# A change to a kernel

A Trainium2 kernel in raw Bass. Each change is traced through the code before it is run; then its result is given, and at the end why.

## The inputs

From the reference program:

~~~python
D_MODEL = 1024
BATCH = 1
SEQ = 512
DEPTH = 2
CHUNK = 64
N_MIXERS = 2
HEAD_SIZE = 64
N_HEADS = D_MODEL // HEAD_SIZE
D_FF = 4 * D_MODEL
CONV_WIDTH = 3
D_DECAY_LORA = 64
D_AAA_LORA = 64
D_MV_LORA = 32
D_GATE_LORA = 160
N_CONV_LAYERS = (DEPTH + 1) // 2
N_RWKV_LAYERS = DEPTH // 2
N_VRES = max(N_RWKV_LAYERS - 1, 0)
N_MOD = 6
NORM_EPS = 1e-6
GN_EPS = 64e-5
DEPTH_2 = 1
N_MEM = 256
RET_HEADS = 4
RET_DV = D_MODEL // 2 // RET_HEADS
RET_DK = RET_DV // 2
RET_QK_W = RET_HEADS * RET_DK
RET_V_W = RET_HEADS * RET_DV
DIFF_HEADS = 4
DIFF_DH = D_MODEL // 2 // DIFF_HEADS // 2
DIFF_DV = 2 * DIFF_DH
DIFF_QK_W = DIFF_HEADS * 2 * DIFF_DH
DIFF_V_W = DIFF_HEADS * DIFF_DV
MIX_W = RET_V_W + DIFF_V_W
IN_COLS = 2 * RET_QK_W + 2 * RET_V_W + 2 * DIFF_QK_W + DIFF_V_W
XATTN_HEADS = 4
XATTN_DH = D_MODEL // XATTN_HEADS
D_FF_2 = ((8 * D_MODEL // 3 + 127) // 128) * 128
RET_CHUNK = 128
Q_BLOCK = 128
ROPE_BASE = 10000.0
EPS = 1e-6
_drawn_inputs = setup_inputs
def setup_inputs(seed=0):
    out = dict(first_inputs(seed))
    for name, value in second_inputs(seed + 1).items():
        if name != "x":
            out[name + "_2"] = value
    return out
def setup_inputs(seed=0):
    import zlib
    import numpy as np
    out = dict(_drawn_inputs(seed))
    spreads = {}
    factors = {'rw_w1': 8.0,
     'rw_w2': 8.0,
     'rw_a0': 6.881,
     'rw_a1': 6.792,
     'rw_a2': 6.791,
     'rw_k_k': 2.892,
     'rw_ln_w': 6.559,
     'rw_ln_b': 8.0,
     'ffn1_norm_2': 6.202,
     'mix_norm_2': 3.218,
     'ret_out_norm_2': 8.0,
     'diff_lq1_2': 4.721,
     'diff_lk1_2': 8.0,
     'diff_out_norm_2': 25.355,
     'xattn_norm_2': 8.0,
     'mem_norm_2': 8.0,
     'ffn2_norm_2': 21.338,
     'final_norm_2': 8.016}
    for name, (base, spread) in spreads.items():
        noise = np.random.default_rng([zlib.crc32(name.encode()), seed]).standard_normal(out[name].shape)
        drawn = base * np.exp(spread * noise) if base else spread * noise
        out[name] = __import__('jax').numpy.asarray(drawn.astype(out[name].dtype))
    for name, factor in factors.items():
        out[name] = (out[name] * factor).astype(out[name].dtype)
    return out
~~~

## The kernel

This version passes the check below. Parts that the changes do not touch are left out, as marked.

~~~python
from contextlib import ExitStack
import math
from concourse import mybir
F32 = mybir.dt.float32
F32R = mybir.dt.float32r
U32 = mybir.dt.uint32
ALU = mybir.AluOpType
ACT = mybir.ActivationFunctionType
AX = mybir.AxisListType.X
MUL, ADD, SUB, MAXO = ALU.mult, ALU.add, ALU.subtract, ALU.max
VECS = ["g00", "g01", "g10", "g11", "final_g", "cw0", "cw1", "cw2",
        "mu0", "mu1", "mu2", "mu3", "mu4", "mu5", "w0", "a0", "k_k", "k_a", "r_k", "ln_w", "ln_b",
# ... lines 13 to 73 left out
    def up(self, sem, *events, by=1):
        self.count[sem] += by
        for e in events:
            self.value[e] = (self.sems[sem], self.count[sem])
        return self.sems[sem], by
    def at(self, *event):
        return self.value[event] if self.counted else (None, 0)
# ... lines 81 to 84 left out
    def wait_ge(self, sem, value):
        if self.eng is not None and self.passed.get(sem.name, 0) < value:
            self.passed[sem.name] = value
            self.eng.wait_ge(sem, value)
class Counted:
    def then_inc(self, sem, by):
        return self
# ... lines 92 to 96 left out
class Banks:
    def __init__(self):
        self.place = {}
        self.again()
    def again(self):
        self.turn = 0
        self.before = {}
        self.held = set()
    def take(self, key, hold=False):
        while self.turn in self.held:
            self.turn = (self.turn + 1) % 8
        b = self.turn
        self.turn = (b + 1) % 8
        if hold:
            self.held.add(b)
        earlier, self.before[b], self.place[key] = self.before.get(b), key, b
        return b, earlier
    def take_two(self, key, hold=False):
# ... lines 115 to 117 left out
        self.turn = (b + 2) % 8
        earlier = [self.before[i] for i in (b, b + 1) if i in self.before]
        self.before[b] = self.before[b + 1] = key
        self.place[key] = b
# ... lines 122 to 124 left out
    def release(self, key, n=1):
        for i in range(n):
            self.held.discard(self.place[key] + i)
# ... lines 128 to 134 left out
    at = [[] for _ in range(25)]
# ... lines 136 to 145 left out
    for hf, i in enumerate([10, 14]):
# ... lines 147 to 154 left out
def scan_order():
    rounds = [[] for _ in range(9 * 3 + 18 + 6)]
    for c in range(4):
        end = 9 * c + 18
        for u in range(2):
            for i, x in enumerate(["ls", "u", "state", "y"]):
                if not (c == 3 and u) and (c + u < 4 or x != "state"):
                    rounds[end + 4 * u + i].append(("through", c, u, x))
    for c in range(4):
        for i, x in enumerate(["pa", "px", "pk", "w"] + [x + str(lv) for lv in range(5) for x in "pqt"][:-1]):
            rounds[9 * c + i] += [("group", c, 0, x), ("group", c, 1, x)]
# ... lines 166 to 172 stand in the diff
    for c in range(2):
        for i, x in enumerate(["squares", "sums", "root", "spread", "apply"]):
            rounds[9 * c + 26 + i].append(("norm", c, x))
    rounds[44].append(("gate_in",))
    rounds[46] += [("norm", 2, "squares"), ("gate_weights", 0)]
    rounds[48] += [("norm", 2, "sums"), ("norm", 2, "root")]
    out = [x for row in rounds for x in row]
    out += [("through", 3, 1, "ls"), ("gate_weights", 1), ("through", 3, 1, "u"), ("norm", 2, "spread"), ("gate", 0),
# ... lines 181 to 196 left out
    at = [[] for _ in range(30)]
# ... lines 198 to 225 left out
    at[18] = [("out", 0), ("out", 1)] + at[18] + [("out", 2)] + [("spread", "diff", hh) for hh in range(3)]
# ... lines 227 to 240 left out
    at = [[] for _ in range(20)]
# ... lines 242 to 260 left out
def build(nc, D, out):
    ctx = ExitStack()
    with ctx:
# ... lines 264 to 271 left out
        S = Signals({n: ctx.enter_context(nc.semaphore("s_" + n)) for n in names})
        B = Banks()
        ps = ctx.enter_context(nc.psum_tensor("ps", [128, 8, 512], F32))
# ... lines 275 to 277 left out
        ident = sb("ident", [128, 128])
        bones = sb("bones", [128, 128])
        cen = sb("cen", [128, 128])
# ... lines 281 to 288 left out
        fct = sb("fct", [128, 8, 8])
# ... lines 290 to 298 left out
        WK = RG + 40960
# ... lines 300 to 319 left out
        ML = [at_("M%df" % i, WK + 32800 + 32768 * i, [128, 8, 512]) for i in range(2)]
        MW = {n: at_("M" + n, WK + o, [128, 8, 512]) for n, o in (("d", 49184), ("a", 65568), ("g", 81952))}
        LR = at_("LR", WK + 16416, [128, 2, 8, 512])
        VY = at_("VY", WK + 49184, [128, 2, 8, 512])
        KVA = at_("KVA", WK + 81952, [128, 3, 8, 512])
# ... lines 325 to 345 left out
        L, R = LR[:, 0], LR[:, 1]
        K, V, A = KVA[:, 0], KVA[:, 1], KVA[:, 2]
        one = eps6[:, 0:1]
# ... lines 349 to 357 left out
        VT = VY[:, 0].rearrange("p a t -> p (a t)").rearrange("p (c n) -> p c n", c=4)
        YT = VY[:, 1]
# ... lines 360 to 362 left out
        ST = nb(18)
        Wkb = [nb(12, 1024), nb(10, 1024), nb(14, 1024)]
        U = sqa[:, 2:4].rearrange("p a t -> p (a t)")
# ... lines 366 to 370 left out
        bc = lambda m, n: m.rearrange("p (o t) -> p o t", o=1).to_broadcast([128, n, m.shape[1]])
        over = lambda m, n: m.rearrange("p (o q t) -> p o q t", o=1, q=1).to_broadcast([128, 2, n, m.shape[1]])
        mA, mR, m1 = [over(msk[:, 64 * i:64 * i + 64], 4) for i in (0, 1, 3)]
        mT = over(msk[:, 128:192], 8)
        id2 = bc(msk[:, 256:320], 8)
# ... lines 376 to 381 stand in the diff
        c64 = lambda x: x.rearrange("p (c t) -> p c t", t=64)
        by64 = lambda x: x.rearrange("p (n t) -> p n t", t=64)
        jf = lambda x: x.rearrange("p (j f t) -> p j f t", j=2, f=4)
        fj = lambda x: x.rearrange("p (f j t) -> p j f t", j=2, f=4)
        half = lambda u: slice(64 * u, 64 * u + 64)
# ... lines 387 to 411 left out
        def taken(*key):
            return ps[:, B.place[key]]
        def taken_two(*key):
            return ps[:, B.place[key]:B.place[key] + 2]
        def odd(x, n):
            return x.rearrange("p (n two b) -> p n two b", two=2, b=n)[:, :, 1]
        def pe_program(pe, on):
            def bank(*key, hold=False):
                b, earlier = B.take(key, hold)
                if earlier is not None:
                    on.wait_ge(*S.at("free", *earlier))
                return ps[:, b]
# ... lines 424 to 492 left out
            def turn(o, x, events, sem, cols=4):
                for j in range(cols):
                    t = pe.transpose(o[:, 128 * j:128 * j + 128], x(j), ident[:, :])
                t.then_inc(*S.up(sem, *events))
# ... lines 497 to 554 left out
            def ready(c, f):
# ... lines 556 to 558 left out
                on.wait_ge(*S.at("R", f))
            def pair_bank(part, c, hf, lv=0):
                return taken_two(part, c, lv) if hf else bank_two(part, c, lv)
            def group(c, hf, part):
                g = 2 * c + hf
                XT, TT, Pm, Mak = XTb[c % 2], TTb[g % 4], Pb[c % 2], Makb[g % 4]
                T = units(Tb[c % 3], hf)
                fs = [4 * hf + i for i in range(4)]
                tokens = lambda u: slice(128 * c + 64 * u, 128 * c + 64 * u + 64)
                if part in ("pa", "pk"):
                    o, x = bank_two(part, c, hf), A if part == "pa" else K
                    for i, f in enumerate(fs):
# ... lines 571 to 577 stand in the diff
                    o = pair_bank("px", c, hf)
                    for i, f in enumerate(fs):
# ... lines 580 to 600 stand in the diff
                    if part[0] == "p":
                        o = pair_bank("p", c, hf, lv)
                        on.wait_ge(*S.at("XT", c))
                        on.wait_ge(*S.at("T", c, hf, lv - 1))
# ... lines 605 to 613 stand in the diff
                    if part[0] == "q":
                        o = pair_bank("q", c, hf, lv)
                        on.wait_ge(*S.at("TT", c, hf, lv - 1))
                        on.wait_ge(*S.at("P", c, lv))
                        for i in range(4):
# ... lines 619 to 635 stand in the diff
                on.wait_ge(*S.at("T", c, hf, lv))
                turn(o, lambda i: T[:, 128 * i:128 * i + 128], [("full", "tt", c, hf, lv)], "mm_scan")
            def through(c, u, part):
# ... lines 639 to 706 stand in the diff
                if part == "sums":
                    o = bank("gsum", c)
                    on.wait_ge(*S.at("gsq", c))
                    for f in range(8):
                        t = pe.matmul(o[:, 2 * f:2 * f + 2], gsq[:, f], bones[:, 0:128:64], start=True, stop=True)
                    t.then_inc(*S.up("mm_scan", ("full", "gsum", c)))
                if part == "spread":
                    o = taken_two("gn", c) if c == 3 else bank_two("gn", c)
                    on.wait_ge(*S.at("grec", c))
                    for f in range(8):
                        for p in range(2):
                            n = 16 * c + 2 * f + p
                            t = pe.matmul(o[half(p), f // 4, 128 * (f % 4):128 * (f % 4) + 128], ur[:, n:n + 1].to_broadcast([128, 64]),
                                          ident[:, :], start=True, stop=True)
                    t.then_inc(*S.up("mm_scan", ("full", "gn", c)))
                    if c == 3:
                        B.release(("gn", c), 2)
            def gate_out(m):
# ... lines 725 to 728 left out
                for k in range(2):
                    on.wait_ge(*S.at("lo", u + k))
                    on.wait_ge(*S.at("ghlo", k))
                    s, w = SLOT[u + k], slice(128 * m, 128 * m + 128)
# ... lines 733 to 736 left out
            for x in SCAN:
                if x[0] == "norm":
                    group_norm(*x[1:])
                if x[0] == "gate":
                    gate_out(x[1])
# ... lines 742 to 753 stand in the diff
                    o = bank("bonus", f)
                    pe.matmul(o, bones[:, :], sqt[f % 2], start=True, stop=True).then_inc(*S.up("mm_scan", ("full", "bonus", f)))
                if x[0] == "group":
                    group(*x[1:])
                if x[0] == "through":
                    through(*x[1:])
            for m in range(8):
                B.release(("gw2", m))
# ... lines 762 to 789 left out
            def attend(what, *x):
# ... lines 791 to 808 left out
                if what == "read":
                    n = x[0]
                    hh, q = ITEMS[n]
                    if q == 0:
                        bank("o", "ret", hh, hold=True)
                        on.wait_ge(*S.at("vt", 4 + hh))
# ... lines 815 to 937 left out
        def act_program(act, on):
# ... lines 939 to 1063 left out
            def mix_first(t):
# ... lines 1065 to 1069 left out
                dst = ML[i][:, f] if t // 8 in (0, 4) else MW[i][:, f]
# ... lines 1071 to 1098 left out
            def value(m):
                on.wait_ge(*S.at("full", "wv", m))
                act.activation(V[:, m], taken("wv", m), ACT.Copy).then_inc(*S.up("a_evac", ("V", m), ("free", "wv", m)))
# ... lines 1102 to 1112 left out
            act.activation(T64[half(0)], taken("da1", 0)[half(0)], ACT.Tanh).then_inc(*S.up("a_evac", ("inner", 0)))
# ... lines 1114 to 1121 left out
            for m in range(8):
# ... lines 1123 to 1126 left out
                act.activation(A[:, m], taken("aw2", m), ACT.Sigmoid, bias=vc("a0", m)).then_inc(*S.up("a_evac", ("A", m), ("free", "aw2", m)))
            dense("gb1", gated(1), lambda i: key_steps("gb1"))
            def keys(i):
                for what, f in KEYS[i]:
                    if what == "mix":
                        mix_high(f)
                    if what == "ex":
                        on.wait_ge(*S.at("used", LAST["gb1"]))
                        on.wait_ge(*S.at("lc2", f))
                        act.activation(K[:, f], X[:, f], ACT.Exp, scale=-SC).then_inc(*S.up("a_mix", ("ex", f)))
# ... lines 1137 to 1139 left out
                        on.wait_ge(*S.at("A", f))
                        act.activation(kab, A[:, f], ACT.Identity, scale=vc("k_a", f), bias=oka[:, f:f + 1]).then_inc(*S.up("a_mix", ("kab", f)))
                    if what == "key":
                        on.wait_ge(*S.at("full", "wk", f))
                        on.wait_ge(*S.at("mixb", 47))
                        act.activation(H8[:, f], taken("wk", f), ACT.Identity, scale=vc("k_k", f)).then_inc(*S.up("a_mix", ("kk", f)))
# ... lines 1146 to 1149 left out
                    if what == "lead":
                        on.wait_ge(*S.at("used", LAST["wk"]))
                        on.wait_ge(*S.at("fc", f))
                        on.wait_ge(*S.at("ex", f))
                        act.activation(c64(L[:, f])[:, :, 1:64], c64(X[:, f])[:, :, 0:63], ACT.Exp, scale=SC).then_inc(*S.up("a_mix", ("l1", f)))
                        act.activation(L[:, f, 0:512:64], lmid[:, f, :], ACT.Exp, scale=-SC).then_inc(*S.up("a_mix", ("l0", f)))
# ... lines 1156 to 1161 left out
            dense("wk", None, keys)
            dense("wr", None, lambda i: keys(i + 12))
            on.wait_ge(*S.at("fct"))
            act.activation(fct[:, :, :], fct[:, :, :], ACT.Exp, scale=SC).then_inc(*S.up("a_mix", ("fce",)))
            def moved(dst, src, *key, event):
                on.wait_ge(*S.at("full", *key))
                act.activation(dst, src, ACT.Copy).then_inc(*S.up("a_scan", event, ("free", *key)))
# ... lines 1169 to 1177 stand in the diff
                    moved(TTb[g % 4], taken("tt", c, hf, lv), "tt", c, hf, lv, event=("TT", c, hf, lv))
# ... lines 1179 to 1198 stand in the diff
                        on.wait_ge(*S.at("full", "gsum", c - 1))
                    else:
                        on.wait_ge(*S.at("full", "bonus", 7))
                    on.wait_ge(*S.at("Y", c, 1))
                    act.activation(gsq, pair(c), ACT.Square).then_inc(*S.up("a_scan", ("gsq", c)))
                if part == "root":
                    on.wait_ge(*S.at("full", "gsum", c))
                    act.activation(ur[:, 16 * c:16 * c + 16], taken("gsum", c)[:, 0:16], ACT.Sqrt, scale=1.0 / 64,
                                   bias=eps6[:, 1:2]).then_inc(*S.up("a_scan", ("gr", c), ("free", "gsum", c)))
            for x in SCAN:
                if x[0] == "norm":
                    group_norm(*x[1:])
                if x == ("gate_in",):
                    on.wait_ge(*S.at("Y", 2, 1))
                    for j in range(2):
                        on.wait_ge(*S.at("gk", j))
                        act.activation(GHs[:, 0, j], GH[:, j], ACT.Copy).then_inc(*S.up("a_scan", ("ghhi", j)))
                if x[0] == "gate_weights":
                    ahead(HALT - 2 + x[1], len(WANT))
                if x[0] == "turned":
                    tokens_first(*x[1:])
                if x[0] == "bonus" and x[2] == 2:
                    f = x[1]
                    on.wait_ge(*S.at("V2", f))
# ... lines 1223 to 1229 stand in the diff
                    through(*x[1:])
            ahead(FIRST["w_o"] - 2, len(WANT))
            for m in range(8):
                if m in (2, 4):
                    ahead(FIRST["w_o"] - 2 + m // 2, len(WANT))
                on.wait_ge(*S.at("og", m))
                act.activation(MX[0][0][:, m], YT[:, m], ACT.Copy).then_inc(*S.up("a_in", ("oghi", m)))
# ... lines 1237 to 1248 left out
            def ffn(n, tag):
                waiting = []
                def finish():
                    j = waiting.pop(0)
                    on.wait_ge(*S.at("h3", n, j))
                    act.activation(HID[:, 0, j], pr[2 * (j % 4) + 1], ACT.Copy).then_inc(*S.up("a_in", ("hhi", n, j)))
# ... lines 1255 to 1269 left out
            def attend(what, *x):
                if what == "vt":
                    k = x[0]
                    dst, c = (rvT, k - 4) if k < 8 else (dvT, k - 20)
                    on.wait_ge(*S.at("full", "turned", k))
                    act.activation(dst[:, :, 128 * c:128 * c + 128], q4(taken("turned", k)),
                                   ACT.Copy).then_inc(*S.up("a_attn", ("vt", k), ("free", "turned", k)))
# ... lines 1277 to 1279 left out
                if what == "store":
# ... lines 1281 to 1287 left out
                    act.activation(so(*x), taken("o", *x), ACT.Copy).then_inc(*S.up("a_attn", ("stored", *x), ("free", "o", *x)))
                if what == "dscore":
# ... lines 1290 to 1293 left out
                    elif n < 2:
                        on.wait_ge(*S.at("vt", 5 + 2 * n))
# ... lines 1296 to 1413 left out
        def dve_program(dve, on):
# ... lines 1415 to 1661 left out
            def keys(i):
                for what, f in KEYS[i]:
# ... lines 1664 to 1676 left out
                    if what == "factor":
# ... lines 1678 to 1681 left out
                        dve.tensor_tensor(K[:, f], K[:, f], kab, MUL).then_inc(*S.up("v_mix", ("K0", f)))
                    if what == "key":
                        on.wait_ge(*S.at("kk", f))
                        on.wait_ge(*S.at("K0", f))
                        dve.tensor_tensor(K[:, f], K[:, f], taken("wk", f), MUL).then_inc(*S.up("v_mix", ("K2", f), ("free", "wk", f)))
# ... lines 1687 to 1690 left out
                            dve.tensor_scalar(u, taken("sums", f)[:, 0:32], 1e-24, None, MAXO).then_inc(*S.up("v_mix", ("mx", f), ("free", "sums", f)))
# ... lines 1692 to 1701 left out
            def receptance(m):
                on.wait_ge(*S.at("full", "wr", m))
                on.wait_ge(*S.at("e", m))
                dve.tensor_tensor(R[:, m], taken("wr", m), X[:, m], MUL).then_inc(*S.up("v_mix", ("R", m), ("free", "wr", m)))
# ... lines 1706 to 1708 left out
            dve.tensor_tensor(fct[:, :, 0:7], fct[:, :, 0:7], lmid[:, :, 1:8], ADD).then_inc(*S.up("v_mix", ("fct",)))
            def group(c, hf, part):
                g = 2 * c + hf
                T, Pm, XT = units(Tb[c % 3], hf), Pb[c % 2], XTb[c % 2]
                if part in ("pa", "pk"):
# ... lines 1714 to 1716 left out
                    if part == "pa":
                        on.wait_ge(*S.at("R", 7))
                        dve.tensor_tensor(fj(T), near, m1, MUL).then_inc(*S.up("v_scan", ("T0", c, hf)))
                        dve.tensor_tensor(jf(units(Mbrb[c % 3], hf)), far, mR, MUL).then_inc(*S.up("v_scan", ("br", c, hf), ("free", "pa", c, hf)))
                        on.wait_ge(*S.at("T0", c, hf))
                        dve.tensor_tensor(by64(T), by64(T), id2, ADD).then_inc(*S.up("v_scan", ("T", c, hf, -1)))
                    else:
                        dve.tensor_tensor(jf(Makb[g % 4]), near, mA, MUL).then_inc(*S.up("v_scan", ("Mak", c, hf)))
                        dve.tensor_tensor(jf(units(Mkrb[c % 3], hf)), far, mR, MUL).then_inc(*S.up("v_scan", ("Mkr", c, hf), ("free", "pk", c, hf)))
                if part == "px" and hf:
                    on.wait_ge(*S.at("full", "px", c))
                    o = taken_two("px", c, 0).rearrange("p q (f t) -> p q f t", t=64)
                    dve.tensor_tensor(XT.rearrange("p (q f t) -> p q f t", q=2, t=64), o, mT, MUL).then_inc(
                        *S.up("v_scan", ("XT", c), ("free", "px", c, 0)))
                if part[0] == "p" and part[1:].isdigit() and hf:
                    lv = int(part[1:])
                    on.wait_ge(*S.at("full", "p", c, lv))
                    o = taken_two("p", c, lv)[:, :, 0:256].rearrange("p u (f t) -> p u f t", t=32)
                    dve.tensor_tensor(Pm.rearrange("p (u f t) -> p u f t", u=2, t=32), o, mP(lv),
                                      MUL).then_inc(*S.up("v_scan", ("P", c, lv), ("free", "p", c, lv)))
                if part[0] == "q" and hf:
                    lv = int(part[1:])
                    n = 2 << lv
                    x = Tb[c % 3].rearrange("p (f j m two b) -> p j f m two b", f=8, j=2, two=2, b=n)[:, :, :, :, 1]
                    on.wait_ge(*S.at("full", "q", c, lv))
                    o = taken_two("q", c, lv)[:, :, 0:256].rearrange("p j (f m b) -> p j f m b", f=8, b=n)
                    dve.tensor_tensor(x[:, 0], x[:, 0], o[:, 0], ADD).then_inc(*S.up("v_scan", ("half", c, lv)))
                    dve.tensor_tensor(x[:, 1], x[:, 1], o[:, 1], ADD).then_inc(
                        *S.up("v_scan", ("T", c, 0, lv), ("T", c, 1, lv), ("free", "q", c, lv)))
            def through(c, u, part):
                cc = 2 * c + u
# ... lines 1748 to 1761 stand in the diff
                    if cc:
                        on.wait_ge(*S.at("ys", cc))
                        dve.tensor_tensor(yv, yv, by64(taken("yu", cc)), ADD).then_inc(*S.up("v_scan", ("Y", c, u), ("free", "yu", cc)))
# ... lines 1765 to 1779 stand in the diff
                    on.wait_ge(*S.at("gr", c))
                    dve.reciprocal(u, u).then_inc(*S.up("v_scan", ("grec", c)))
                if part == "apply":
                    on.wait_ge(*S.at("full", "gn", c))
                    x = pair(c)
                    dve.tensor_tensor(x, x, taken_two("gn", c).rearrange("p a (f t) -> p (a f) t", t=128), MUL).then_inc(
                        *S.up("v_scan", ("gx", c), ("free", "gn", c)))
                    on.wait_ge(*S.at("gx", c))
                    w = vc("ln_w", 0, 8).rearrange("p (f o) -> p f o", o=1).to_broadcast([128, 8, 128])
                    dve.tensor_tensor(x, x, w, MUL).then_inc(*S.up("v_scan", ("gw", c)))
                    on.wait_ge(*S.at("gw", c))
                    on.wait_ge(*S.at("V3", 7))
                    dve.tensor_tensor(x, x, V[:, :, 128 * c:128 * c + 128], ADD).then_inc(*S.up("v_scan", ("o", c)))
            for x in SCAN:
                if x[0] == "norm":
                    group_norm(*x[1:])
                if x == ("gate_in",):
                    for j in range(2):
                        on.wait_ge(*S.at("ghhi", j))
                        dve.tensor_tensor(GHs[:, 1, j], GH[:, j], GHs[:, 0, j].bitcast(F32), SUB).then_inc(*S.up("v_scan", ("ghlo", j)))
                if x[0] == "gate_weights":
                    ahead(HALT - 2 + x[1], len(WANT))
                if x[0] == "bonus":
                    f = x[1]
                    if x[2] == 0:
                        on.wait_ge(*S.at("R", f))
                        on.wait_ge(*S.at("K2", f))
                        if f >= 2:
                            on.wait_ge(*S.at("full", "bonus", f - 2))
                        dve.scalar_tensor_tensor(out=sqt[f % 2], in0=R[:, f], scalar=vc("r_k", f), in1=K[:, f], op0=MUL,
# ... lines 1810 to 1816 stand in the diff
                if x[0] == "through":
                    through(*x[1:])
            ahead(FIRST["w_o"] - 2, len(WANT))
            for m in range(8):
# ... lines 1821 to 1824 left out
                dve.tensor_tensor(YT[:, m], YT[:, m], taken("gw2", m), MUL).then_inc(*S.up("v_evac", ("og", m), ("free", "gw2", m)))
                if m % 2 == 0:
                    on.wait_ge(*S.at("oghi", m))
                    dve.tensor_tensor(MX[0][1][:, m], YT[:, m], MX[0][0][:, m].bitcast(F32), SUB).then_inc(*S.up("v_in", ("oglo", m)))
# ... lines 1829 to 2138 left out
def kernel(**inp):
# ... lines 2140 to 2144 left out
    def blocks(w, m=128):
        K, N = w.shape
# ... lines 2147 to 2166 left out
    def kpieces(w, per=8):
        K, N = w.shape
        return w.reshape(K // 128, 128, N // (128 * per), 128 * per).transpose(2, 0, 1, 3)
    def woven(*ws):
        K = ws[0].shape[0]
# ... lines 2172 to 2247 left out
~~~

## The check

Each version is built for the chip and then run in the instruction-level simulator with its race detector on. The run must end, and the outputs must be finite and agree with the reference within bounds. A version can fail by a data race, a semaphore race, a deadlock, NaN or inf, wrong values, a read of memory that it has not written, or a refusal by the build. The simulator fills memory that was never written with NaN and refuses most reads of bytes that still belong to an earlier tile.

## Change 1, to the kernel above

~~~diff
--- before.py
+++ after.py
@@ -166,7 +166,8 @@
         for i, x in enumerate(["at", "kt"]):
             rounds[9 * c + (4 if c else 10) + i].append(("turned", c, x))
     for f in range(8):
-        rounds[f // 3].append(("turn", f))
+        if f % 2 == 0:
+            rounds[f // 3].append(("turn", f))
         rounds[f].append(("bonus", f, 0))
         rounds[f + 1].append(("bonus", f, 1))
         rounds[f + 2].append(("bonus", f, 2))
@@ -376,6 +377,7 @@
         mP = lambda lv: over(msk[:, 320 + 32 * lv:352 + 32 * lv], 8)
         q4 = lambda x: x.rearrange("p (j t) -> p j t", j=4)
         q2 = lambda x: x.rearrange("p (j t) -> p j t", j=2)
+        home = lambda p, u: slice(64 * (p ^ u), 64 * (p ^ u) + 64)
         units = lambda x, hf: x[:, 512 * hf:512 * hf + 512]
         gsq = sqa[:, 0:2].rearrange("p a (f t) -> p (a f) t", t=128)
         pair = lambda c: YT[:, :, 128 * c:128 * c + 128]
@@ -571,7 +573,7 @@
                         ready(c, f)
                         for u in range(2):
                             for p in range(2):
-                                t = pe.matmul(o[half(u), p, 128 * i:128 * i + 128], x[half(p), f, tokens(u)], LR[half(p), :, f, tokens(u)],
+                                t = pe.matmul(o[home(p, u), u, 128 * i:128 * i + 128], x[half(p), f, tokens(u)], LR[half(p), :, f, tokens(u)],
                                               start=True, stop=True)
                     t.then_inc(*S.up("mm_scan", ("full", part, c, hf)))
                 elif part == "px":
@@ -580,21 +582,20 @@
                         for u in range(2):
                             for p in range(2):
                                 n = 256 * hf + 64 * i
-                                t = pe.matmul(o[half(u), p, n:n + 64], L[half(p), f, tokens(u)], A[half(p), f, tokens(u)],
+                                t = pe.matmul(o[home(p, u), u, n:n + 64], L[half(p), f, tokens(u)], A[half(p), f, tokens(u)],
                                               start=True, stop=True)
                     if hf:
                         t.then_inc(*S.up("mm_scan", ("full", "px", c)))
                 elif part == "w":
-                    o = [bank("w", c, hf, 0), bank("w", c, hf, 1)]
+                    o = bank("w", c, hf)
                     on.wait_ge(*S.at("Mak", c, hf))
                     for i, f in enumerate(fs):
-                        on.wait_ge(*S.at("VT", f))
-                        for p in range(2):
-                            for u in range(2):
-                                n = 256 * p + 64 * i
-                                t = pe.matmul(o[u][half(u), n:n + 64], Mak[half(u), n:n + 64], VT[half(u), c, 128 * f + 64 * p:128 * f + 64 * p + 64],
-                                              start=True, stop=True)
-                    t.then_inc(*S.up("mm_scan", ("full", "w", c, hf, 0), ("full", "w", c, hf, 1)))
+                        for u in range(2):
+                            on.wait_ge(*S.at("VT", f // 2 * 2, u))
+                            for p in range(2):
+                                n, h, v = 256 * u + 64 * i, home(p, u), 128 * f + 64 * u
+                                t = pe.matmul(o[h, n:n + 64], Mak[h, n:n + 64], VT[h, c, v:v + 64], start=True, stop=True)
+                    t.then_inc(*S.up("mm_scan", ("full", "w", c, hf)))
                     turned(c, hf, -1)
                 else:
                     lv = int(part[1:])
@@ -605,9 +606,9 @@
                         for i in range(4):
                             for p in range(2):
                                 for u in range(2):
-                                    n, m = 512 * p + 256 * hf + 64 * i, 128 * i + 64 * p
+                                    n, m, h = 512 * u + 256 * hf + 64 * i, 128 * i + 64 * u, home(p, u)
                                     at = 128 * hf + 32 * i
-                                    t = pe.matmul(o[half(p), u, at:at + 32], XT[half(u), n:n + 64], odd(T[half(u), m:m + 64], 2 << lv),
+                                    t = pe.matmul(o[half(u), p, at:at + 32], XT[h, n:n + 64], odd(T[h, m:m + 64], 2 << lv),
                                                   start=True, stop=True)
                         if hf:
                             t.then_inc(*S.up("mm_scan", ("full", "p", c, lv)))
@@ -619,17 +620,22 @@
                             for u in range(2):
                                 for p in range(2):
                                     at = 128 * hf + 32 * i
-                                    t = pe.matmul(o[half(u), p, at:at + 32], TT[half(p), 128 * i + 64 * u:128 * i + 64 * u + 64],
-                                                  Pm[half(p), 256 * u + at:256 * u + at + 32], start=True, stop=True)
+                                    n = 128 * i + 64 * (p ^ u)
+                                    t = pe.matmul(o[home(p, u), u, at:at + 32], TT[half(u), n:n + 64],
+                                                  Pm[half(u), 256 * p + at:256 * p + at + 32], start=True, stop=True)
                         if hf:
                             t.then_inc(*S.up("mm_scan", ("full", "q", c, lv)))
                     if part[0] == "t":
                         turned(c, hf, lv)
             def tokens_first(c, part):
                 x = A if part == "at" else K
-                for hf in range(2):
-                    o = bank(part, c, hf)
-                    turn(o, lambda j: x[:, 4 * hf + j, 128 * c:128 * c + 128], [("full", part, c, hf)], "mm_scan")
+                for u in range(2):
+                    o = bank(part, c, u)
+                    for f in range(8):
+                        for p in range(2):
+                            t = pe.matmul(o[home(p, u), 64 * f:64 * f + 64], x[half(p), f, 128 * c + 64 * u:128 * c + 64 * u + 64],
+                                          ident[half(p), half(p)], start=True, stop=True)
+                    t.then_inc(*S.up("mm_scan", ("full", part, c, u)))
             def turned(c, hf, lv):
                 T = units(Tb[c % 3], hf)
                 o = bank("tt", c, hf, lv)
@@ -639,68 +645,60 @@
                 cc = 2 * c + u
                 cs = slice(128 * c + 64 * u, 128 * c + 64 * u + 64)
                 T, Mbr, Mkr, Wk = Tb[c % 3], Mbrb[c % 3], Mkrb[c % 3], Wkb[c % 3]
-                place = lambda f, p: 512 * (f // 4) + 256 * p + 64 * (f % 4)
+                heads = lambda hf: [(4 * hf + i, i, p) for i in range(4) for p in range(2)]
+                own = slice(128 * c + 64 * u, 128 * c + 64 * u + 64)
                 if part == "ls" and cc:
-                    o = [bank("ls", cc, 0), bank("ls", cc, 1)]
-                    on.wait_ge(*S.at("S", cc - 1))
-                    for f in range(8):
-                        for p in range(2):
-                            t = pe.matmul(o[p][half(u), 64 * f:64 * f + 64], L[half(p), f, cs], ST[half(p), 64 * f:64 * f + 64],
+                    for hf in range(2):
+                        o = bank("ls", cc, hf)
+                        on.wait_ge(*S.at("S", cc - 1, hf))
+                        for f, i, p in heads(hf):
+                            t = pe.matmul(o[home(p, u), 64 * i:64 * i + 64], L[half(p), f, cs], ST[half(p), 64 * f:64 * f + 64],
                                           start=True, stop=True)
-                    t.then_inc(*S.up("mm_scan", ("full", "ls", cc, 0), ("full", "ls", cc, 1)))
-                    o = [bank("ys", cc, 0), bank("ys", cc, 1)]
-                    for f in range(8):
-                        for p in range(2):
-                            t = pe.matmul(o[p][half(p), 64 * f:64 * f + 64], ST[half(p), 64 * f:64 * f + 64], R[half(p), f, cs],
+                        t.then_inc(*S.up("mm_scan", ("full", "ls", cc, hf)))
+                    o = bank("ys", cc)
+                    for hf in range(2):
+                        for f, i, p in heads(hf):
+                            t = pe.matmul(o[half(p), 64 * f:64 * f + 64], ST[half(p), 64 * f:64 * f + 64], R[half(p), f, cs],
                                           start=True, stop=True)
                     t.then_inc(*S.up("mm_scan", ("full", "ys", cc)))
                 if part == "u":
-                    for p in range(2):
-                        o = bank("u", cc, p)
-                        for hf in range(2):
-                            on.wait_ge(*S.at("w", c, hf, u))
-                            on.wait_ge(*S.at("T", c, hf, 4))
-                        if cc:
-                            on.wait_ge(*S.at("wk", cc, p))
-                        for f in range(8):
-                            n = 128 * f + 64 * p
-                            t = pe.matmul(o[half(u), 64 * f:64 * f + 64], T[half(u), n:n + 64],
-                                          Wk[half(u), 512 * p + 64 * f:512 * p + 64 * f + 64], start=True, stop=True)
-                        t.then_inc(*S.up("mm_scan", ("full", "u", cc, p)))
-                    if cc < 7:
-                        o = bank("state", cc, hold=True)
-                        for hf in range(2):
-                            on.wait_ge(*S.at("turned", "at", c, hf))
-                            on.wait_ge(*S.at("turned", "kt", c, hf))
-                        for f in range(8):
-                            for p in range(2):
-                                n, v = slice(128 * c + 64 * p, 128 * c + 64 * p + 64), 128 * f + 64 * p
-                                pe.matmul(o[half(p), 64 * f:64 * f + 64], K[half(u), f, n], VT[half(u), c, v:v + 64], start=f == 0, stop=False)
+                    for hf in range(2):
+                        o = bank("u", cc, hf)
+                        on.wait_ge(*S.at("T", c, hf, 4))
+                        on.wait_ge(*(S.at("wk", cc, hf) if cc else S.at("w", c, hf)))
+                        for f, i, p in heads(hf):
+                            h, n = home(p, u), 128 * f + 64 * u
+                            t = pe.matmul(o[h, 64 * i:64 * i + 64], T[h, n:n + 64], Wk[h, 512 * u + 64 * f:512 * u + 64 * f + 64],
+                                          start=True, stop=True)
+                        t.then_inc(*S.up("mm_scan", ("full", "u", cc, hf)))
+                    for hf in range(2 if cc < 7 else 0):
+                        o = bank("state", cc, hf, hold=True)
+                        on.wait_ge(*S.at("turned", "at", c, u))
+                        on.wait_ge(*S.at("turned", "kt", c, u))
+                        for f, i, p in heads(hf):
+                            h, v = home(p, u), 128 * f + 64 * u
+                            pe.matmul(o[half(p), 64 * i:64 * i + 64], K[h, f, own], VT[h, c, v:v + 64], start=i == 0, stop=False)
                     o = bank("yu", cc, hold=True)
-                    for f in range(8):
-                        for p in range(2):
-                            n, v = place(f, p), 128 * f + 64 * p
-                            pe.matmul(o[half(p), 64 * f:64 * f + 64], VT[half(u), c, v:v + 64], Mkr[half(u), n:n + 64], start=f == 0, stop=False)
+                    for hf in range(2):
+                        for f, i, p in heads(hf):
+                            h, n, v = home(p, u), 512 * hf + 256 * u + 64 * i, 128 * f + 64 * u
+                            pe.matmul(o[half(p), 64 * f:64 * f + 64], VT[h, c, v:v + 64], Mkr[h, n:n + 64], start=f == 0, stop=False)
                 if part == "state":
-                    o = taken("state", cc)
-                    for p in range(2):
-                        on.wait_ge(*S.at("U", cc, p))
-                    for f in range(8):
-                        for p in range(2):
-                            n = slice(128 * c + 64 * p, 128 * c + 64 * p + 64)
-                            t = pe.matmul(o[half(p), 64 * f:64 * f + 64], A[half(u), f, n], U[half(u), 512 * p + 64 * f:512 * p + 64 * f + 64],
-                                          start=False, stop=f == 7)
-                    t.then_inc(*S.up("mm_scan", ("full", "state", cc)))
-                    B.release(("state", cc))
+                    for hf in range(2):
+                        o = taken("state", cc, hf)
+                        on.wait_ge(*S.at("U", cc, hf))
+                        for f, i, p in heads(hf):
+                            h, n = home(p, u), 512 * u + 64 * f
+                            t = pe.matmul(o[half(p), 64 * i:64 * i + 64], A[h, f, own], U[h, n:n + 64], start=False, stop=i == 3)
+                        t.then_inc(*S.up("mm_scan", ("full", "state", cc, hf)))
+                        B.release(("state", cc, hf))
                 if part == "y":
                     o = taken("yu", cc)
-                    for p in range(2):
-                        on.wait_ge(*S.at("U", cc, p))
-                    for f in range(8):
-                        for p in range(2):
-                            n = place(f, p)
-                            t = pe.matmul(o[half(p), 64 * f:64 * f + 64], U[half(u), 512 * p + 64 * f:512 * p + 64 * f + 64], Mbr[half(u), n:n + 64],
-                                          start=False, stop=f == 7)
+                    for hf in range(2):
+                        on.wait_ge(*S.at("U", cc, hf))
+                        for f, i, p in heads(hf):
+                            h, n, m = home(p, u), 512 * hf + 256 * u + 64 * i, 512 * u + 64 * f
+                            t = pe.matmul(o[half(p), 64 * f:64 * f + 64], U[h, m:m + 64], Mbr[h, n:n + 64], start=False, stop=f == 7)
                     t.then_inc(*S.up("mm_scan", ("full", "yu", cc)))
                     B.release(("yu", cc))
             def group_norm(c, part):
@@ -742,12 +740,15 @@
                 if x[0] == "turned":
                     tokens_first(*x[1:])
                 if x[0] == "turn":
-                    f = x[1]
-                    o = bank("vt", f)
-                    on.wait_ge(*S.at("V", f))
-                    for j in range(4):
-                        t = pe.matmul(o[:, 128 * j:128 * j + 128], V[:, f, 128 * j:128 * j + 128], cen[:, :], start=True, stop=True)
-                    t.then_inc(*S.up("mm_scan", ("full", "vt", f)))
+                    for u in range(2):
+                        o = bank("vt", x[1], u)
+                        for f in (x[1], x[1] + 1):
+                            on.wait_ge(*S.at("V", f))
+                            for c in range(4):
+                                for p in range(2):
+                                    n, tokens = 256 * (f % 2) + 64 * c, slice(128 * c + 64 * u, 128 * c + 64 * u + 64)
+                                    t = pe.matmul(o[home(p, u), n:n + 64], V[half(p), f, tokens], cen[half(p), half(p)], start=True, stop=True)
+                        t.then_inc(*S.up("mm_scan", ("full", "vt", x[1], u)))
                 if x[0] == "bonus" and x[2] == 1:
                     f = x[1]
                     on.wait_ge(*S.at("bn", f))
@@ -1169,9 +1170,8 @@
             def group(c, hf, part):
                 g = 2 * c + hf
                 if part == "w":
-                    for u in range(2):
-                        dst = Wkb[c % 3][half(u)].rearrange("p (q n) -> p q n", q=2)[:, :, 256 * hf:256 * hf + 256]
-                        moved(dst, q2(taken("w", c, hf, u)[half(u)]), "w", c, hf, u, event=("w", c, hf, u))
+                    dst = q2(Wkb[c % 3])[:, :, 256 * hf:256 * hf + 256]
+                    moved(dst, q2(taken("w", c, hf)), "w", c, hf, event=("w", c, hf))
                     moved(TTb[g % 4], taken("tt", c, hf, -1), "tt", c, hf, -1, event=("TT", c, hf, -1))
                 elif part[0] == "t":
                     lv = int(part[1:])
@@ -1179,20 +1179,19 @@
             def tokens_first(c, part):
                 x = A if part == "at" else K
                 on.wait_ge(*S.at("bn", 7))
-                for hf in range(2):
-                    moved(x[:, 4 * hf:4 * hf + 4, 128 * c:128 * c + 128], q4(taken(part, c, hf)), part, c, hf,
-                          event=("turned", part, c, hf))
+                for u in range(2):
+                    moved(x[:, :, 128 * c + 64 * u:128 * c + 64 * u + 64], by64(taken(part, c, u)), part, c, u,
+                          event=("turned", part, c, u))
             def through(c, u, part):
                 cc = 2 * c + u
                 if part == "u":
                     if cc == 0:
                         on.wait_ge(*S.at("fce"))
-                    moved(U[half(u), 0:512], taken("u", cc, 0)[half(u)], "u", cc, 0, event=("U", cc, 0))
+                    moved(U[:, 512 * u:512 * u + 256], taken("u", cc, 0)[:, 0:256], "u", cc, 0, event=("U", cc, 0))
                 if part == "ls" and cc:
                     on.wait_ge(*S.at("full", "ys", cc))
-                    for p in range(2):
-                        act.activation(YT[half(p), :, 64 * cc:64 * cc + 64], by64(taken("ys", cc, p)[half(p)]),
-                                       ACT.Copy).then_inc(*S.up("a_scan", ("ys", cc), ("free", "ys", cc, p)))
+                    act.activation(YT[:, :, 64 * cc:64 * cc + 64], by64(taken("ys", cc)),
+                                   ACT.Copy).then_inc(*S.up("a_scan", ("ys", cc), ("free", "ys", cc)))
             def group_norm(c, part):
                 if part == "squares":
                     if c:
@@ -1223,7 +1222,9 @@
                     act.activation(V[:, f], V[:, f], ACT.Identity, bias=vc("ln_b", f)).then_inc(*S.up("a_scan", ("V3", f)))
                 if x[0] == "turn":
                     f = x[1]
-                    moved(VT[:, :, 128 * f:128 * f + 128], taken("vt", f).rearrange("p (c n) -> p c n", c=4), "vt", f, event=("VT", f))
+                    for u in range(2):
+                        dst = VT[:, :, 128 * f:128 * f + 256].rearrange("p c (a b t) -> p b a c t", a=2, b=2)[:, u]
+                        moved(dst, taken("vt", f, u).rearrange("p (a c t) -> p a c t", a=2, c=4), "vt", f, u, event=("VT", f, u))
                 if x[0] == "group":
                     group(*x[1:])
                 if x[0] == "through":
@@ -1748,14 +1749,15 @@
                 Wk = Wkb[c % 3]
                 if part == "ls" and cc:
                     for hf in range(2):
-                        on.wait_ge(*S.at("w", c, hf, u))
-                    for p in range(2):
-                        on.wait_ge(*S.at("full", "ls", cc, p))
-                        dst = Wk[half(u), 512 * p:512 * p + 512]
-                        dve.tensor_tensor(dst, dst, taken("ls", cc, p)[half(u)], ADD).then_inc(*S.up("v_scan", ("wk", cc, p), ("free", "ls", cc, p)))
+                        on.wait_ge(*S.at("w", c, hf))
+                        on.wait_ge(*S.at("full", "ls", cc, hf))
+                        dst = Wk[:, 512 * u + 256 * hf:512 * u + 256 * hf + 256]
+                        dve.tensor_tensor(dst, dst, taken("ls", cc, hf)[:, 0:256], ADD).then_inc(
+                            *S.up("v_scan", ("wk", cc, hf), ("free", "ls", cc, hf)))
                 if part == "u":
                     on.wait_ge(*S.at("full", "u", cc, 1))
-                    dve.tensor_copy(U[half(u), 512:1024], taken("u", cc, 1)[half(u)]).then_inc(*S.up("v_scan", ("U", cc, 1), ("free", "u", cc, 1)))
+                    dve.tensor_copy(U[:, 512 * u + 256:512 * u + 512], taken("u", cc, 1)[:, 0:256]).then_inc(
+                        *S.up("v_scan", ("U", cc, 1), ("free", "u", cc, 1)))
                 if part == "y":
                     on.wait_ge(*S.at("full", "yu", cc))
                     yv = YT[:, :, 64 * cc:64 * cc + 64]
@@ -1765,15 +1767,18 @@
                     else:
                         dve.tensor_copy(yv, by64(taken("yu", cc))).then_inc(*S.up("v_scan", ("Y", c, u), ("free", "yu", cc)))
                 if part == "state":
-                    fb = fct[:, :, cc:cc + 1].to_broadcast([128, 8, 64])
-                    on.wait_ge(*S.at("full", "state", cc))
                     on.wait_ge(*S.at("fce"))
-                    if cc:
-                        dve.tensor_tensor(ST, ST, taken("state", cc), ADD).then_inc(*S.up("v_scan", ("S0", cc), ("free", "state", cc)))
-                        on.wait_ge(*S.at("S0", cc))
-                        dve.tensor_tensor(by64(ST), by64(ST), fb, MUL).then_inc(*S.up("v_scan", ("S", cc)))
-                    else:
-                        dve.tensor_tensor(by64(ST), by64(taken("state", cc)), fb, MUL).then_inc(*S.up("v_scan", ("S", cc), ("free", "state", cc)))
+                    for hf in range(2):
+                        fb = fct[:, 4 * hf:4 * hf + 4, cc:cc + 1].to_broadcast([128, 4, 64])
+                        x = ST[:, 256 * hf:256 * hf + 256]
+                        o = taken("state", cc, hf)[:, 0:256]
+                        on.wait_ge(*S.at("full", "state", cc, hf))
+                        if cc:
+                            dve.tensor_tensor(x, x, o, ADD).then_inc(*S.up("v_scan", ("S0", cc, hf), ("free", "state", cc, hf)))
+                            on.wait_ge(*S.at("S0", cc, hf))
+                            dve.tensor_tensor(by64(x), by64(x), fb, MUL).then_inc(*S.up("v_scan", ("S", cc, hf)))
+                        else:
+                            dve.tensor_tensor(by64(x), by64(o), fb, MUL).then_inc(*S.up("v_scan", ("S", cc, hf), ("free", "state", cc, hf)))
             def group_norm(c, part):
                 if part == "root":
                     u = ur[:, 16 * c:16 * c + 16]
@@ -1810,7 +1815,7 @@
                                                  op1=MUL).then_inc(*S.up("v_scan", ("bn", f)))
                     if x[2] == 2:
                         on.wait_ge(*S.at("full", "bonus", f))
-                        on.wait_ge(*S.at("full", "vt", f))
+                        on.wait_ge(*S.at("full", "vt", f // 2 * 2, 1))
                         dve.tensor_tensor(V[:, f], V[:, f], taken("bonus", f), MUL).then_inc(*S.up("v_scan", ("V2", f), ("free", "bonus", f)))
                 if x[0] == "group":
                     group(*x[1:])
~~~

### Trace

1. The hunks in order:
- `scan_order`: `turn` items only for even f.
- `home(p, u)`: partitions 64*(p^u) onward.
- PE `pa`/`pk`/`px`: output half and bank index change.
- PE `w`: one bank instead of two; it waits on `VT` keyed (even f, u).
- PE `p`/`q`: operand halves, columns and banks change.
- `tokens_first`: 64x64 identity matmuls, one bank per u.
- `through`: `ls`, `u`, `state` split by hf; `ys` becomes one bank; two `state` banks are held.
- PE `turn`: two banks per pair of f.
- ACT: `w`, `turned`, `U`, `ys` and `VT` moves reshaped.
- DVE: `wk`, `U`, `ST` reshaped; the bonus wait is rekeyed.

2. Layout of T. `pa` writes `o[home(p, u), u, 128 * i...]`. For u=0, p=0/1 give halves 0/1; for u=1, halves 1/0. All four (half, bank) cells are filled once. DVE stores `fj(T)` with j the bank, so head (f,p), chunk u sits at T[home, 128i+64u]. `jf` puts Mak, Mbr and Mkr at 256u+64i. The `near`/`far` lines are left out, but they cut the same shape as before. The later reads `n = 256 * u + 64 * i` and `512 * hf + 256 * u + 64 * i` match.

3. Can two row tiles write one bank and quadrant at once? In `pa`, bank u and half h are reached only from row half h^u.
- `p`: bank p, half u, row p^u.
- `q`: bank u, row half u only.
- `w` and `u`: row h to half h.
- `ls`, `turned` and `vt`: row p to half p^u, with u fixed per bank.
- `state`/`yu`: row p^u to half p, with u fixed by cc, in both the opening and closing matmuls.
- `ys`: row p to half p.

Each bank x quadrant keeps one row tile. The Trainium skill's PSUM page measures the collision per bank x quadrant, so none arises.

4. The level recurrence. XT is stored by (bank, f, t), so 512u+256hf+64i is the read `n`. Take hf=1, i=3, u=1, p=0: h is half 1, n=960, m=448. `odd` selects 32 columns; the output is half 1, bank 0, at=224. Pm then holds it at [half(1), 224], which `q` reads as 256*0+224. TT is the transpose of a 128-column block: partition 64u+col, column 64h+row. The stationary `TT[half(u), 128i + 64 * (p ^ u)]` is therefore right, and its contraction rows match `Pm[half(u)]`. The output at home, bank u, is added by DVE where j is the bank. Consistent.

5. VT. Bank columns are 256*(f%2)+64c, that is (a c t). The destination `"p c (a b t) -> p b a c t"` indexed by u gives [128,2,4,64], three free dims on both sides. The value lands at 128f+64u, home half, as `v` reads. The centering uses `cen[half(p), half(p)]`. Are off-diagonal blocks lost? `cen`'s fill is left out; a head is 64 wide and centering is per head, so those blocks should be zero.

6. VT order. `w` waits on `("VT", f // 2 * 2, u)` for both u. Turns 0 and 2 are in round 0, turn 4 in round 1, turn 6 in round 2; `w` for c=0 is in round 3. DVE overwrites V only after `("full", "vt", f // 2 * 2, 1)`, the later bank, whose matmuls cover both f and both u. V(f+1) is awaited inside the turn. No early overwrite.

7. In-place turn of A and K. PE reads tokens 128c+64u for a given u, and ACT writes just those columns after that bank's full event. The u=1 reads touch other columns. `pa`, `px`, `pk` for chunk c precede it on PE, whose matmuls complete in order. The bonus read of K is covered by `("bn", 7)`. `K[h, f, own]` matches the bank layout 64f at home(p,u). Identity matmul computes x.T, equal to the old transpose.

8. Wk and U. `q2` of a 1024-column tile with 256hf gives 512u+256hf+64i; the `u` matmul reads 512u+64f, equal. DVE adds `ls` bank columns 0:256, all 128 partitions filled by p=0/1. The removed waits on `w` by u are replaced: cc=0 waits on `w`; others on `wk`, which DVE issues after `w`. U at 512u+256hf is written by ACT for hf=0 and DVE for hf=1, and both consumers wait on `("U", cc, hf)`. Reuse two steps later follows a full `u`, behind the old reads on PE.

9. Does `yu` still wait for Mkr and Mbr? They are earlier `v_scan` increments than T(c,1,4), which the hf=1 loop awaits before `yu`. DVE is strict FIFO, so the count covers them.

10. Accumulation bits. `state` starts at i=0 for p=0 and p=1, clearing each half once in each hf bank; later columns find clear bits and overwrite, then `A` matmuls add. `yu` starts only for f=0, so hf=1 never clears. The unwritten 256:512 columns of `state`, `u` and `ls` banks are never read.

11. State. ST columns 256hf are updated under `full state cc hf`, after PE's `ls` and `ys` reads in queue order. `S0` is awaited before the multiply. The previous S for each hf was awaited by PE before this full event. `fct` is sliced 4hf:4hf+4, matching. `ys` waits on both S through the `ls` loop.

12. Banks. `state` plus `yu` now hold three of eight. Can a take wait on a release that lies behind it? In round 28, `gsum` of c=0 sits at g; `u`, `state`, `yu` take five, the p2 pair two, so the px pair can wrap to g. Its free comes from ACT `root`; ACT has no work for px items between, so it reaches `root` alone. Bonus(0): after its take come turn 4 (two) and pk pairs (four), fewer than the old three plus four. `gn` of c=0 in round 29: round 30 takes six after the pair, where it was eight. At cc=7 no state bank is taken and `ys` takes one fewer. The tail with `gw2` and the reserved `gn` pair is left out; its bank phase shifts, which the printed lines cannot settle.

13. Each new key is freed: `vt f u`, `w c hf`, `at/kt c u`, `ls`, `u`, `state cc hf`, `ys cc` all appear in a `("free", ...)` event with the same fields. Operands stay legal: compute reads take one PSUM input.

14. No fault is found. The riskiest new access is the `q` matmul's TT half and column, closed by `n = 128 * i + 64 * (p ^ u)` with `home(p, u)` output. The remaining doubt is the unseen tail allocation. The forecast is a pass.

Verdict before the run: it passes the check (chance of passing: 85 in 100).

### Result

The version passed the check. It also gave the right result on a Trainium2 chip.

## Why change 1 passed

A near version failed with a data race:

~~~text
PsumBankConflict: PSUM bank conflict (core 0): PE WRITE(ps) and the earlier PE WRITE(ps) both use PSUM bank 6, partitions 64-95, and nothing orders them: the earlier instruction is PE instruction #3106 and engine PE is only synchronized with PE instructions through #3072. PSUM collision: two Tensor Engine matmuls from different row tiles (stationary operands at SBUF partitions 64 and 0, tiling mode 64x64) write the same PSUM bank quadrant (partitions 64-127 and 64-127) without ordering. The PE array runs different row tiles of one tiling mode concurrently; on trn2 this is NRT error 1004 (PSUM_COLLISION) at 4 or more fp32 columns per matmul and silently wrong sums at 1-2 columns.
[cut]
~~~

From that version to this one (the hunks that bear on the fault; 6 others are left out):

~~~diff
--- before.py
+++ after.py
@@ -629,13 +630,11 @@
             def tokens_first(c, part):
                 x = A if part == "at" else K
-                for hf in range(2):
-                    o = bank(part, c, hf)
-                    for i in range(4):
-                        for u in range(2):
-                            for p in range(2):
-                                n, tokens = 128 * i + 64 * u, slice(128 * c + 64 * u, 128 * c + 64 * u + 64)
-                                t = pe.matmul(o[home(p, u), n:n + 64], x[half(p), 4 * hf + i, tokens], ident[half(p), half(p)],
-                                              start=True, stop=True)
-                    t.then_inc(*S.up("mm_scan", ("full", part, c, hf)))
+                for u in range(2):
+                    o = bank(part, c, u)
+                    for f in range(8):
+                        for p in range(2):
+                            t = pe.matmul(o[home(p, u), 64 * f:64 * f + 64], x[half(p), f, 128 * c + 64 * u:128 * c + 64 * u + 64],
+                                          ident[half(p), half(p)], start=True, stop=True)
+                    t.then_inc(*S.up("mm_scan", ("full", part, c, u)))
             def turned(c, hf, lv):
                 T = units(Tb[c % 3], hf)
@@ -742,12 +741,13 @@
                     tokens_first(*x[1:])
                 if x[0] == "turn":
-                    f = x[1]
-                    o = bank("vt", f)
-                    on.wait_ge(*S.at("V", f))
-                    for cc in range(8):
-                        for p in range(2):
-                            t = pe.matmul(o[home(p, cc % 2), 64 * cc:64 * cc + 64], V[half(p), f, 64 * cc:64 * cc + 64], cen[half(p), half(p)],
-                                          start=True, stop=True)
-                    t.then_inc(*S.up("mm_scan", ("full", "vt", f)))
+                    for u in range(2):
+                        o = bank("vt", x[1], u)
+                        for f in (x[1], x[1] + 1):
+                            on.wait_ge(*S.at("V", f))
+                            for c in range(4):
+                                for p in range(2):
+                                    n, tokens = 256 * (f % 2) + 64 * c, slice(128 * c + 64 * u, 128 * c + 64 * u + 64)
+                                    t = pe.matmul(o[home(p, u), n:n + 64], V[half(p), f, tokens], cen[half(p), half(p)], start=True, stop=True)
+                        t.then_inc(*S.up("mm_scan", ("full", "vt", x[1], u)))
                 if x[0] == "bonus" and x[2] == 1:
                     f = x[1]
~~~

In the products that read rows `half(p)` and write `home(p, u)`, output half h is written from SBUF row half `p` = h^`u`. A bank of such a product that takes both `p` therefore stays safe without a wait or an explicit drain only while `u` is constant in it. The easiest places to break this are the two token-first products. Here `o = bank(part, c, u)` and `o = bank("vt", x[1], u)` open a bank per `u`, so half 1 receives only rows 64 for `u`=0 and only rows 0 for `u`=1.

The near version put both chunks in one bank. Its `vt` loop wrote `o[home(p, cc % 2), 64 * cc:64 * cc + 64]`. `cc`=0, `p`=1 reaches half 1 from rows 64, and `cc`=1, `p`=0 reaches half 1 from rows 0, at different columns with no wait between them. Its `tokens_first` did the same with `u` in the inner loop. The message reports this: stationary operands at 64 and 0, bank 6, partitions 64-127. It does not name the pair. The first `turn` stands in round 0 and the first `turned` in round 10, so `vt` is likely.

The deciding rule is in both the message and the PSUM page: unordered TensorE writes from different row tiles of one tiling mode may not share a bank x quadrant, even at disjoint columns. The six other hunks between the two versions are not printed.

The trace in hindsight. The forecast was right. Step 3 decided it: `turned` and `vt` go "row p to half p^u, with u fixed per bank", which is what the near version lacked.

Step 12 has one false placement: "In round 28, gsum of c=0". `squares` is at 9 * 0 + 26, so `sums`, which takes that bank, is in round 27; `root` is in round 28. The five banks of `u`, `state` and `yu` and the `p2` pair in round 28 recount correctly, as do six against eight in round 30.

Step 6 is loose where it says that the later `vt` bank's matmuls "cover both f and both u": they cover only `u`=1, and the `u`=0 matmuls are covered because they stand earlier in PE's queue. Its conclusion holds.

Step 5 inferred the fill of `cen`, step 2 the `near`/`far` cut, and step 12 left the tail's banks open. The pass settles these for this build. Step 14 called the `q` operand riskiest; the near run points to the bank sharing already closed in step 3.

To carry over. When a change to 64-row matmuls crosses input half and output half by chunk, list for each PSUM bank and output half which stationary row halves write it between waits. Two row halves of one tiling mode there, with no wait or explicit drain between them, collide even at disjoint columns.
